# A change to a kernel

A Trainium2 kernel in raw Bass. Each change is traced through the code before it is run; then its result is given, and at the end why.

## The inputs

From the reference program:

~~~python
D_MODEL = 1024
BATCH = 1
SEQ = 512
DEPTH = 1
CHUNK = 64
Q_BLOCK = 128
TOKEN_BLOCK = 128
EPS = 1e-6
SB_HEADS = 8
SB_HEAD_DIM = 64
SB_WIDTH = SB_HEADS * SB_HEAD_DIM
MLA_HEADS = 8
MLA_NOPE_DIM = 64
MLA_ROPE_DIM = 32
MLA_QK_DIM = MLA_NOPE_DIM + MLA_ROPE_DIM
MLA_V_DIM = 64
MLA_Q_RANK = 384
MLA_KV_RANK = 256
MLA_WIDTH = MLA_HEADS * MLA_V_DIM
ROPE_THETA = 10000.0
MIX_WIDTH = SB_WIDTH + MLA_WIDTH
IN_SPLITS = (SB_WIDTH, 2 * SB_WIDTH, 3 * SB_WIDTH,
             3 * SB_WIDTH + MLA_Q_RANK,
             3 * SB_WIDTH + MLA_Q_RANK + MLA_KV_RANK)
IN_PROJ_WIDTH = 3 * SB_WIDTH + MLA_Q_RANK + MLA_KV_RANK + MLA_ROPE_DIM
PEER_HEADS = 8
PEER_N_KEYS = 128
PEER_N_EXPERTS = PEER_N_KEYS * PEER_N_KEYS
PEER_KEY_DIM = 256
PEER_HALF_DIM = PEER_KEY_DIM // 2
PEER_TOPK = 16
HEAD_DIM = 64
N_HEADS = D_MODEL // HEAD_DIM
ML_HEADS = N_HEADS // 4
FOX_HEADS = (N_HEADS - ML_HEADS) // 2
MOBA_HEADS = N_HEADS - ML_HEADS - FOX_HEADS
FOX_W = FOX_HEADS * HEAD_DIM
def setup_inputs(seed=0):
    out = dict(first_inputs(seed))
    for name, value in second_inputs(seed + 1).items():
        if name != "x":
            out[name + "_2"] = value
    return out
def setup_inputs(seed=0):
    import zlib
    import numpy as np
    out = dict(_drawn_inputs(seed))
    spreads = {}
    factors = {'attn_norm': 2.718,
     'cq_norm': 5.819,
     'ckv_norm': 3.772,
     'q_norm': 5.11,
     'k_norm': 5.144,
     'sb_out_norm': 5.322,
     'mla_out_norm': 5.332,
     'ffn_norm': 8.0,
     'peer_w_q': 5.248,
     'peer_sub_keys': 5.24,
     'peer_u': 5.77,
     'peer_v': 5.215,
     'b_ada_2': 7.261,
     'norm1_g_2': 8.0,
     'norm2_g_2': 22.819,
     'fox_f_bias_2': 25.389,
     'fox_q_g_2': 23.049,
     'fox_k_g_2': 25.532,
     'ml_conv_b_2': 64.0,
     'ml_i_bias_2': 64.0,
     'ml_f_bias_2': 43.493,
     'ml_h_g_2': 64.0,
     'moba_q_g_2': 24.601,
     'moba_k_g_2': 22.799,
     'ml_conv_w_2': 6.075}
    for name, (base, spread) in spreads.items():
        noise = np.random.default_rng([zlib.crc32(name.encode()), seed]).standard_normal(out[name].shape)
        drawn = base * np.exp(spread * noise) if base else spread * noise
        out[name] = __import__('jax').numpy.asarray(drawn.astype(out[name].dtype))
    for name, factor in factors.items():
        out[name] = (out[name] * factor).astype(out[name].dtype)
    return out
~~~

## The kernel

This version passes the check below. Parts that the changes do not touch are left out, as marked.

~~~python
from contextlib import ExitStack
import math
import numpy as np
import concourse.bass as bass
import concourse.mybir as mybir
F32 = mybir.dt.float32
F32R = mybir.dt.float32r
BF16 = mybir.dt.bfloat16
I32 = mybir.dt.int32
U32 = mybir.dt.uint32
ALU = mybir.AluOpType
ACT = mybir.ActivationFunctionType
# ... lines 13 to 15 left out
T = 512
TB = T // P
# ... lines 18 to 21 left out
SB_H, HD = 8, 64
# ... lines 23 to 29 left out
ML_H, FOX_H, MOBA_H = 4, 6, 6
SM_H = FOX_H + MOBA_H
# ... lines 32 to 43 left out
def program(nc, a, out):
    with ExitStack() as ctx:
# ... lines 46 to 50 left out
        def sem(name):
            return ctx.enter_context(nc.semaphore(name))
# ... lines 53 to 58 left out
        hT, hT_r = sb_twin("hT", [P, KD, T])
# ... lines 60 to 64 left out
        ones = sb("ones", [P, T])
# ... lines 66 to 71 left out
        GQ, GK = 2, 2 + SM_H
        gains = sb("gains", [P, GK + SM_H])
# ... lines 74 to 81 left out
        def view(start, *dims, of=None):
            n = math.prod(dims)
            assert start + n <= ARENA, (start, dims)
            ap = arena[:, start:start + n] if of is None else of[:, :]
            if len(dims) == 2:
                ap = ap.rearrange("p (a b) -> p a b", b=dims[1])
            if len(dims) == 3:
                ap = ap.rearrange("p (a b c) -> p a b c", b=dims[1], c=dims[2])
            return ap
# ... lines 91 to 125 left out
        def norm_T(tag, src, segments, dst, dstT, gain_cols=None, shift_cols=None, gain_row=None,
# ... lines 127 to 133 left out
            with nc.Block() as block:
# ... lines 135 to 143 left out
                def _(act):
# ... lines 145 to 157 left out
                    for k in range(kt):
                        act.wait_ge(turned, k + 1)
                        o, i = dstT[:, k, :], psum[k % 4][:, 0:nt * P]
                        if shift_cols is not None:
                            ins = nc.scalar.activation(o, i, ACT.Identity, scale=gain_cols(k), bias=shift_cols(k))
# ... lines 163 to 213 left out
        def attention(tag, kind, heads, K, scratch, stage, q_gain, k_gain, v, dst, mask, kbias=None,
# ... lines 215 to 217 left out
            qT, kT = view(s0 + 768, 512), view(s0 + 1280, 512)
# ... lines 219 to 236 left out
            with nc.Block() as block:
# ... lines 238 to 242 left out
                def _(pool):
                    nc.gpsimd.memset(qT[K:, :], 0.0)
                    pool.drain()
                    nc.gpsimd.memset(kT[K:, :], 0.0)
# ... lines 247 to 257 left out
                def _(pe):
# ... lines 259 to 270 left out
                    def score(h, tb):
                        n = width(tb)
                        pe.wait_ge(probs_ready, TB * h + tb + 1)
                        nc.tensor.matmul(s_ps[tb % AHEAD][:, 0:n], qT[:, tb * P:(tb + 1) * P], kT[:, 0:n],
# ... lines 275 to 346 left out
                def _(act):
# ... lines 348 to 364 left out
                    def block_of(h, tb):
                        n, b = width(tb), tb % AHEAD
                        s = s_ps[b][:, 0:n]
                        if kind == "softmax":
                            act.wait_ge(ready_for_exp, TB * h + tb + 1)
                            act.wait_ge(turned, TB * h + tb + 1)
                            nc.scalar.activation(probs[:, b, 0:n], s, ACT.Exp, bias=peak[:, tb:tb + 1],
                                                 accum_out=total[:, tb:tb + 1]).then_inc(probs_ready, 1)
                        elif kind == "mlstm":
                            act.wait_ge(scores, TB * h + tb + 1)
                            act.wait_ge(probs_ready, TB * h + tb + 1)
                            nc.scalar.activation(work[:, b, 0:n], decay_ps[b][:, 0:n], ACT.Exp,
                                                 bias=decay[1](tb, h)).then_inc(half, 1)
                        else:
# ... lines 379 to 384 left out
                            nc.scalar.activation(work[:, b, 0:n], work[:, b, 0:n], ACT.Ln,
                                                 bias=1.0).then_inc(half, 1)
# ... lines 387 to 425 left out
                def _(dve):
# ... lines 427 to 433 left out
                    def prepare(h):
                        if stage:
                            dve.wait_ge(k_turned, h + 1)
                            dve.wait_ge(scores, TB * h)
                            if k_gain is None:
                                nc.vector.tensor_copy(kT[0:K, :], k_ps[0:K, :]).then_inc(k_ready, 1)
                            elif kbias:
                                nc.vector.tensor_scalar(kT[0:K, :], k_ps[0:K, :], k_gain(h), None, ALU.mult)
                                nc.vector.tensor_copy(kT[K:K + 1, :], kbias(h)).then_inc(k_ready, 1)
                            else:
                                nc.vector.tensor_scalar(kT[0:K, :], k_ps[0:K, :], k_gain(h), None,
                                                        ALU.mult).then_inc(k_ready, 1)
                        else:
                            dve.wait_ge(scores, TB * h)
                            nc.vector.tensor_copy(kT[0:K, :], qk_T(h)[1]).then_inc(k_ready, 1)
# ... lines 449 to 530 left out
        GT = 2 * P
        U_RING, V_RING, DIAG, Q_T, SC = 0, R * D, 2 * R * D, 2 * R * D + R * P, 2 * R * D + R * P + 2 * GT
        W_Q = SC + 2 * PH * 2 * PN
# ... lines 534 to 574 left out
        with nc.Block() as block:
# ... lines 576 to 625 left out
            def _(pe):
# ... lines 627 to 629 left out
                for i in range(2):
                    nc.tensor.transpose(psum[0][0:SM_H, P + 8 + i:P + 9 + i], bias_row[0:1, i, 0:SM_H], ident[0:1, 0:1])
# ... lines 632 to 635 left out
            def _(dve):
# ... lines 637 to 664 left out
                nc.vector.tensor_copy(bias_cols[0:SM_H, :], psum[0][0:SM_H, P + 8:P + 10])
# ... lines 666 to 919 left out
        (pads_zeroed, q_turned, k_turned, q_ready, k_ready, scored, logged, ready_for_exp, probs_ready, turned, turned_out,
         summed, stored) = attention_sems
        counts_from_zero(attention_sems)
        UNITS = 4 * SB_H
        class Att:
            pass
        def att_places(group, gap, offsets, sb_kT, mla_kT, sb_qT, mla_qT, s_ps, t_ps, o_ps, k_ps, q_ps, scratch, shared):
# ... lines 927 to 929 left out
            p.kT, p.qT = (sb_kT, mla_kT), (sb_qT, mla_qT)
# ... lines 931 to 938 left out
        def due(p, slot, stage):
            at = slot - p.offsets[stage]
            u = at // p.gap
            return u + p.group * UNITS if at % p.gap == 0 and 0 <= u < UNITS else None
        def head_due(p, slot, lead):
            at = slot + lead
            n = at // (2 * p.gap)
            return n + p.group * UNITS // 2 if at % (2 * p.gap) == 0 and 0 <= n < UNITS // 2 else None
        def head_bufs(p, head):
            kind, h = head // SB_H % 2, head % SB_H
            n = len(p.kT[kind])
            return kind, h, n, p.qT[kind][head % n], p.kT[kind][head % n]
# ... lines 951 to 971 left out
        def copy_q(p, act, head):
# ... lines 973 to 976 left out
            after(act, scored, 2 * (head - n) + 2)
            nc.scalar.activation(qT[0:K, :], p.q_ps[0:K, 0:GT], ACT.Copy,
                                 scale=gains[0:K, 0:1] if kind else float(HD) ** -0.5).then_inc(q_ready, 1)
        def copy_k(p, dve, head):
            kind, h, n, _, kT = head_bufs(p, head)
# ... lines 982 to 984 left out
            after(dve, scored, 2 * (head - n) + 2)
            if kind:
                nc.vector.tensor_scalar(kT[0:K, :], p.k_ps[0:K, 0:p.n_max], gains[0:K, 1:2], None,
                                        ALU.mult).then_inc(k_ready, 1)
            else:
                nc.vector.tensor_copy(kT[0:K, :], p.k_ps[0:K, 0:p.n_max]).then_inc(k_ready, 1)
        def score(p, pe, u):
            kind, h, tb, n = unit_of(p, u)
            _, _, _, qT, kT = head_bufs(p, u // 2)
# ... lines 994 to 998 left out
            nc.tensor.matmul(s[:, 0:n], qT[:, u % 2 * P:(u % 2 + 1) * P], kT[:, 0:n], start=True, stop=False)
            nc.tensor.matmul(s[:, tb * P:n], ident_bf[:, :], (chunk_mask if kind else strict_mask)[:, :], start=False,
                             stop=True).then_inc(scored, 1)
        def log_one_plus(p, act, u):
# ... lines 1003 to 1006 left out
            act.wait_ge(scored, u + 1)
# ... lines 1008 to 1012 left out
            nc.scalar.activation(o, o, ACT.Ln, bias=1.0).then_inc(logged, 1)
        def before_exp(p, dve, u):
            kind, h, tb, n = unit_of(p, u)
            s = p.s_ps[u % len(p.s_ps)][:, 0:n]
            if kind:
                dve.wait_ge(scored, u + 1)
# ... lines 1019 to 1021 left out
            dve.wait_ge(logged, u // UNITS * (UNITS // 2) + u % UNITS + 1)
# ... lines 1023 to 1030 left out
        def exponents(p, act, u):
# ... lines 1032 to 1034 left out
            if kind:
                after(act, stored, u - 1)
                nc.scalar.activation(p.probs[:, 0:n], p.s_ps[u % len(p.s_ps)][:, 0:n], ACT.Exp, bias=peak[:, u % 2:u % 2 + 1],
# ... lines 1038 to 1040 left out
        def turn_probs(p, pe, u):
# ... lines 1042 to 1044 left out
            if p.shared and (u + 1) // 2 + 1 <= UNITS:
# ... lines 1046 to 1054 left out
        def sum_values(p, pe, u):
# ... lines 1056 to 1058 left out
            if p.shared and u // 2 + 2 <= UNITS:
# ... lines 1060 to 1086 left out
        A_SLOTS = range(-3, 2 * UNITS + 8)
# ... lines 1088 to 1238 left out
        BE = B0 + att_b.gap * UNITS + 4
# ... lines 1240 to 1284 left out
        conv_k = view(PROJ_SB + 5632, 2, T)
        log_f, m_i = view(PROJ_SB + 6656, T), view(PROJ_SB + 7168, T)
# ... lines 1287 to 1289 left out
        ss_2, ml_cols = view(SMALL2, 2, 2 * SM_H), view(SMALL2 + 48, 2, 2, ML_H)
# ... lines 1291 to 1295 left out
        class Gates:
            def __init__(self, at, n):
                self.pre, self.t = view(at, GT), view(at + GT, GT)
                self.cum, self.bias, self.top, self.floor = (view(at + 2 * GT + i * n, n) for i in range(4))
        gate_of = [Gates(W_Q, GT), Gates(18432, T)]
# ... lines 1301 to 1333 left out
        g2_pre, g2_log, g2_done, g2_floor = sem("g2_pre"), sem("g2_log"), sem("g2_done"), sem("g2_floor")
        g2_turned, cols_ready = sem("g2_turned"), sem("cols_ready")
        conv_loaded, conv_summed, conv_ready = sem("conv_loaded"), sem("conv_summed"), sem("conv_ready")
# ... lines 1337 to 1340 left out
        row_moved, ones_ready = sem("row_moved"), sem("ones_ready")
# ... lines 1342 to 1360 left out
        def load_w_out_a(sync, i):
            if i < 2:
                sync.wait_ge(in2_summed, 9 + i)
            else:
                sync.wait_ge(stored, 3 * UNITS)
# ... lines 1366 to 1372 left out
        def rms_square(act, g, i):
            act.drain()
            after(act, r2_summed, 2 * g + i)
            nc.scalar.activation(squares_of[g].rearrange("p n d -> p (n d)"), proj2_of[g][:, i, 0:SM_QK],
                                 ACT.Square).then_inc(r2_squared, 1)
        def rms_reduce(dve, g, i):
            dve.wait_ge(r2_squared, 2 * g + i + 1)
            ins = nc.vector.tensor_reduce(ss_2[:, i, :], squares_of[g], AX, ALU.add)
            if i == 1:
                dve.drain()
                both = ss_2.rearrange("p b n -> p (b n)")
                ins = nc.vector.tensor_scalar(both, both, 1.0 / HD, EPS, ALU.mult, ALU.add)
            ins.then_inc(r2_summed, 1)
# ... lines 1386 to 1391 left out
        def rms_scale(dve, g, i):
            dve.wait_ge(r2_ready, g + 1)
            heads = proj2_of[g][:, i, 0:SM_QK].rearrange("p (n d) -> p n d", d=HD)
            nc.vector.tensor_tensor(heads, heads, ss_2[:, i, :].unsqueeze(2).to_broadcast([P, 2 * SM_H, HD]),
                                    ALU.mult).then_inc(r2_scaled, 1)
        def gates_add(dve, g, ps):
            nc.vector.tensor_scalar(gate_of[g].pre[0:NG, :], ps[0:NG, 0:GT], gate_bias[0:NG, 0:1], None, ALU.add)
            nc.vector.tensor_scalar(m_i[MF:MF + ML_H, g * GT:(g + 1) * GT], ps[MF:MF + ML_H, GT:2 * GT],
                                    gate_bias[MF:MF + ML_H, 1:2], None, ALU.add).then_inc(g2_pre, 1)
        def gates_log(act, g):
            pre, t = gate_of[g].pre, gate_of[g].t
# ... lines 1403 to 1407 left out
            nc.scalar.activation(t[0:NG, :], t[0:NG, :], ACT.Ln, bias=1.0).then_inc(g2_log, 1)
        def gates_sum(dve, g):
            w, n, r = gate_of[g], (g + 1) * GT, slice(MF, MF + ML_H)
            dve.wait_ge(places_ready, g + 1)
            nc.vector.tensor_scalar(w.bias[0:SM_H, 0:n], w.bias[0:SM_H, 0:n], bias_cols[0:SM_H, 1:2], None, ALU.mult)
# ... lines 1413 to 1418 left out
            nc.vector.scalar_tensor_tensor(out=w.bias[0:SM_H, 0:n], in0=w.cum[0:SM_H, 0:n], scalar=bias_cols[0:SM_H, 0:1],
                                           in1=w.bias[0:SM_H, 0:n], op0=ALU.mult, op1=ALU.add)
            nc.vector.tensor_tensor(w.bias[r, 0:n], m_i[r, 0:n], w.cum[r, 0:n], ALU.subtract)
            dve.drain()
            nc.vector.tensor_tensor_scan(w.top[r, 0:n], w.bias[r, 0:n], w.bias[r, 0:n], 0.0, ALU.max, ALU.max)
# ... lines 1424 to 1426 left out
            nc.vector.tensor_scalar(w.top[r, 0:n], w.top[r, 0:n], -1.0, None, ALU.mult).then_inc(g2_done, 1)
        def gates_floor(act, g):
            o = gate_of[g].floor[MF:MF + ML_H, g * GT:(g + 1) * GT]
            act.wait_ge(g2_done, g + 1)
            nc.scalar.activation(o, o, ACT.Exp, scale=-1.0).then_inc(g2_floor, 1)
        def gates_turn(pe, g, ps):
            r = slice(MF, MF + ML_H)
            pe.wait_ge(g2_floor, g + 1)
            for i, rows_of in enumerate((gate_of[g].top, gate_of[g].floor)):
# ... lines 1436 to 1454 left out
        def silu(act, g):
# ... lines 1456 to 1461 left out
            nc.scalar.activation(conv_k[:, :, g * GT:(g + 1) * GT], conv_out_of[g][:, 2:4, :], ACT.Silu).then_inc(conv_ready, 1)
# ... lines 1463 to 1468 left out
        def gate_square(act, g):
            act.wait_ge(stored, (3 + g) * UNITS)
# ... lines 1471 to 1494 left out
        def o2_turn(pe, g, k):
            if k == 0:
                pe.wait_ge(stored, (3 + g) * UNITS)
# ... lines 1498 to 1509 left out
                                       start=(k == 0), stop=(k == KD - 1))
            if k == KD - 1:
                ins.then_inc(o2_summed, 1)
        def o2_add(dve, g, b, banks):
            tb = 2 * g + b
            dve.wait_ge(o2_summed, tb + 1)
            dve.wait_ge(g_copied, 1)
            for half in range(2):
                c = slice(half * 512, (half + 1) * 512)
                nc.vector.tensor_tensor(rows[:, tb, c], banks[half][:, :], gate_row[:, c], ALU.mult)
            dve.drain()
            nc.vector.tensor_tensor(x[:, tb, :], x[:, tb, :], rows[:, tb, :], ALU.add).then_inc(o2_added, 1)
        class Att2:
            pass
        def att2_places(g, gap, offsets, q_lead, s_ps, decay_ps, t_ps, o_ps, k_ps, q_ps, qT, kT, probs, probsT, work0, rows_in_k,
                        o_beside_s):
            p = Att2()
            p.o_beside_s = o_beside_s
            p.g, p.gap, p.offsets, p.q_lead, p.n_max = g, gap, offsets, q_lead, GT * (g + 1)
            p.s_ps, p.decay_ps, p.t_ps, p.o_ps, p.k_ps, p.q_ps = s_ps, decay_ps, t_ps, o_ps, k_ps, q_ps
            p.qT, p.kT, p.probs, p.probsT, p.work0, p.rows_in_k = qT, kT, probs, probsT, work0, rows_in_k
            p.U0, p.E0, p.H0, p.L0 = (2 + g) * UNITS, 2 * UNITS + 2 * SM_H * g, UNITS + SM_H * g, UNITS + 2 * ML_H * g
            return p
        def due2(p, slot, stage):
            at = slot - p.offsets[stage]
            return at // p.gap if at % p.gap == 0 and 0 <= at // p.gap < UNITS else None
        def head2_due(p, slot, lead):
            at = slot + lead
            return at // (2 * p.gap) if at % (2 * p.gap) == 0 and 0 <= at // (2 * p.gap) < SM_H else None
        def unit2(p, u):
            tb = 2 * p.g + u % 2
            return u // 2, tb, (tb + 1) * P, u // 2 >= SM_H
        def turn_head2(p, pe, h):
            if h == 0:
                pe.wait_ge(r2_scaled, 2 * p.g + 2)
            pe.wait_ge(q_ready, p.H0 + h)
            pe.wait_ge(k_ready, p.H0 + h)
            for b in range(2):
                ins = nc.tensor.transpose(p.q_ps[0:HD, b * P:(b + 1) * P], proj2_of[p.g][:, b, h * HD:(h + 1) * HD], ident[:, :])
            ins.then_inc(q_turned, 1)
            for tb in range(2 * p.g + 2):
                ins = nc.tensor.transpose(p.k_ps[0:HD, tb * P:(tb + 1) * P],
                                          proj2_of[tb // 2][:, tb % 2, SM_W + h * HD:SM_W + (h + 1) * HD], ident[:, :])
            ins.then_inc(k_turned, 1)
        def copy_q2(p, act, h):
            act.wait_ge(k_turned if p.o_beside_s else q_turned, p.H0 + h + 1)
            act.wait_ge(scored, p.U0 + 2 * (h - len(p.qT)) + 2 if h >= len(p.qT) else p.U0)
            nc.scalar.activation(p.qT[h % len(p.qT)][0:HD, :], p.q_ps[0:HD, 0:GT], ACT.Copy,
                                 scale=gains[0:HD, GQ + h:GQ + h + 1]).then_inc(q_ready, 1)
        def copy_k2(p, engine, scaled, h):
            engine.wait_ge(k_turned, p.H0 + h + 1)
            engine.wait_ge(scored, p.U0 + 2 * (h - len(p.kT)) + 2 if h >= len(p.kT) else p.U0)
            scaled(p.kT[h % len(p.kT)][0:HD, :], p.k_ps[0:HD, 0:p.n_max], gains[0:HD, GK + h:GK + h + 1]).then_inc(k_ready, 1)
        def scaled_dve(out, src, gain):
            return nc.vector.tensor_scalar(out, src, gain, None, ALU.mult)
        def scaled_act(out, src, gain):
            return nc.scalar.activation(out, src, ACT.Copy, scale=gain)
        def score2(p, pe, u):
            h, tb, n, ml = unit2(p, u)
            s = p.s_ps[u % 2][:, 0:n]
            t = slice(u % 2 * P, u % 2 * P + P)
            if u >= 2:
                if unit2(p, u - 2)[3]:
                    pe.wait_ge(ready_for_exp, p.U0 + u - 1)
                else:
                    pe.wait_ge(probs_ready, p.E0 + u - 1)
            if p.o_beside_s and u >= 3:
                pe.wait_ge(stored, p.U0 + u - 2)
            if ml:
                if p.o_beside_s and u > 2 * SM_H:
                    pe.wait_ge(logged, p.L0 + u - 2 * SM_H)
                if h == SM_H:
                    pe.wait_ge(conv_ready, p.g + 1)
                    pe.wait_ge(g2_done, p.g + 1)
                nc.tensor.matmul(s, conv_q_of[p.g][:, h - SM_H, t], conv_k[:, (h - SM_H) // 2, 0:n], start=True, stop=True)
                o, m = p.decay_ps[u % 2][:, 0:n], MF + h - SM_H
                nc.tensor.matmul(o, ident[:, m:m + 1].to_broadcast([P, P]), gate_of[p.g].bias[:, 0:n],
                                 start=True, stop=False)
            else:
                o = s
# ... lines 1590 to 1597 stand in the diff
                    if h == 0:
                        pe.wait_ge(g2_done, p.g + 1)
                    nc.tensor.matmul(s, p.qT[h % len(p.qT)][0:HD, t], p.kT[h % len(p.kT)][0:HD, 0:n], start=True, stop=False)
                    nc.tensor.matmul(s, ident[:, h:h + 1].to_broadcast([P, P]), gate_of[p.g].bias[:, 0:n],
                                     start=False, stop=False)
            nc.tensor.matmul(o[:, tb * P:n], ident_bf[:, :], causal_mask[:, :], start=False, stop=True).then_inc(scored, 1)
        def exp_decay2(p, act, u):
            h, tb, n, ml = unit2(p, u)
            if ml:
                act.wait_ge(scored, p.U0 + u + 1)
                act.wait_ge(ready_for_exp, p.U0 + u)
                act.wait_ge(cols_ready, p.g + 1)
                nc.scalar.activation(p.work0[:, 0:n], p.decay_ps[u % 2][:, 0:n], ACT.Exp,
                                     bias=ml_cols[:, 0, u % 2, h - SM_H:h - SM_H + 1]).then_inc(logged, 1)
        def before_exp2(p, dve, u):
            h, tb, n, ml = unit2(p, u)
            s = p.s_ps[u % 2][:, 0:n]
            if not ml:
                dve.wait_ge(scored, p.U0 + u + 1)
                dve.wait_ge(probs_ready, p.E0 + max(u - 1, 0))
                nc.vector.tensor_reduce(peak[:, u % 2:u % 2 + 1], s, AX, ALU.max, negate=True).then_inc(ready_for_exp, 1)
                return
            dve.wait_ge(logged, p.L0 + u - 2 * SM_H + 1)
            dve.wait_ge(turned, p.U0 + u - 1)
            nc.vector.scalar_tensor_tensor(out=p.probs[u % 2][:, 0:n], in0=s, scalar=HD ** -0.5, in1=p.work0[:, 0:n],
                                           op0=ALU.mult, op1=ALU.mult,
                                           accum_out=total2[:, u % 4:u % 4 + 1]).then_inc(ready_for_exp, 1)
        def exponents2(p, act, u):
            h, tb, n, ml = unit2(p, u)
            if not ml:
                act.wait_ge(ready_for_exp, p.U0 + u + 1)
                act.wait_ge(turned, p.U0 + max(u - 1, 0))
                act.wait_ge(stored, p.U0 + max(u - 3, 0))
                nc.scalar.activation(p.probs[u % 2][:, 0:n], p.s_ps[u % 2][:, 0:n], ACT.Exp, bias=peak[:, u % 2:u % 2 + 1],
                                     accum_out=total2[:, u % 4:u % 4 + 1]).then_inc(probs_ready, 1)
        def turn_probs2(p, pe, u):
            h, tb, n, ml = unit2(p, u)
            if ml:
                pe.wait_ge(ready_for_exp, p.U0 + u + 1)
            else:
                pe.wait_ge(probs_ready, p.E0 + u + 1)
            pe.wait_ge(turned_out, p.U0 + u)
            for j in range(tb + 1):
                ins = nc.tensor.transpose(p.t_ps[:, j * P:(j + 1) * P], p.probs[u % 2][:, j * P:(j + 1) * P], ident[:, :])
            ins.then_inc(turned, 1)
        def copy_probs2(p, engine, copy, u):
            h, tb, n, ml = unit2(p, u)
            engine.wait_ge(turned, p.U0 + u + 1)
            engine.wait_ge(summed, p.U0 + u)
            copy(p.probsT[:, 0:n], p.t_ps[:, 0:n]).then_inc(turned_out, 1)
        def sum_values2(p, pe, u):
            h, tb, n, ml = unit2(p, u)
            pe.wait_ge(turned_out, p.U0 + u + 1)
            pe.wait_ge(stored, p.U0 + u)
            if p.o_beside_s and u + 1 < UNITS:
                if unit2(p, u + 1)[3]:
                    pe.wait_ge(ready_for_exp, p.U0 + u + 2)
                else:
                    pe.wait_ge(probs_ready, p.E0 + u + 2)
            for j in range(tb + 1):
                v = (mvo_of[j // 2][:, j % 2, (h - SM_H) * HD:(h - SM_H + 1) * HD] if ml else
                     proj2_of[j // 2][:, j % 2, SM_QK + h * HD:SM_QK + (h + 1) * HD])
                ins = nc.tensor.matmul(p.o_ps[u % 2], p.probsT[:, j * P:(j + 1) * P], v, start=(j == 0), stop=(j == tb))
            ins.then_inc(summed, 1)
        def store_out2(p, dve, u):
            h, tb, n, ml = unit2(p, u)
            r, t = recip2[:, u % 4:u % 4 + 1], total2[:, u % 4:u % 4 + 1]
            dve.wait_ge(summed, p.U0 + u + 1)
            if ml:
                nc.vector.scalar_tensor_tensor(out=r, in0=t, scalar=-1.0, in1=ml_cols[:, 1, u % 2, h - SM_H:h - SM_H + 1],
                                               op0=ALU.mult, op1=ALU.max)
                dve.drain()
                nc.vector.tensor_tensor(t, t, r, ALU.max)
                dve.drain()
            nc.vector.reciprocal(r, t)
            dve.drain()
            nc.vector.tensor_scalar(rows[:, tb, h * HD:(h + 1) * HD], p.o_ps[u % 2], r, None, ALU.mult).then_inc(stored, 1)
        att2_a = att2_places(0, 3, (0, 1, 2, 3, 4, 5, 7, 8), 2, psum[4:6], [psum[7]] * 2, psum[6],
                             [psum[5][:, GT:GT + HD], psum[4][:, GT:GT + HD]], psum[7][:, GT:], psum[7],
                             [late[:, 1024:1280]], [late[:, 1280:1536]],
# ... lines 1678 to 1682 left out
        Y0 = U2 + 3 * UNITS + 6
# ... lines 1684 to 1755 left out
        def block2_act(act, slot):
# ... lines 1757 to 1771 left out
            if 7 <= slot < 7 + KD:
                k = slot - 7
                act.wait_ge(b_turned, 2 * KD + k + 1)
                nc.scalar.activation(hT_of[0][:, k, :], IN2_BANKS[k % 3][:, 0:GT], ACT.Identity, scale=mod_gain[:, k:k + 1],
                                     bias=mod[:, SH1 + k:SH1 + k + 1]).then_inc(b_copied, 1)
# ... lines 1777 to 1794 left out
            if slot == R0:
                act.wait_ge(q_summed, 4 * PH)
                rms_square(act, 0, 0)
            if slot == R0 + 2:
                rms_square(act, 0, 1)
# ... lines 1800 to 1824 left out
        def block2_dve(dve, slot):
# ... lines 1826 to 1832 left out
            if slot == R0 + 1:
                rms_reduce(dve, 0, 0)
            if slot == R0 + 3:
                rms_reduce(dve, 0, 1)
            if slot == R0 + 5:
                rms_scale(dve, 0, 0)
            if slot == R0 + 6:
                rms_scale(dve, 0, 1)
# ... lines 1841 to 1875 left out
        with nc.Block() as block:
            @block.sync
            def _(sync):
                for Q in range(1, PH + 1):
                    load_w_q(sync, Q)
                sync.wait_ge(stored, 2 * UNITS)
# ... lines 1882 to 1897 left out
            def _(pool):
# ... lines 1899 to 1905 left out
                for i in range(STEPS + 1):
                    for j in range(PK):
                        if i == 2 * PH + 5 and j == 0:
                            pool.wait_ge(q_copied, 2 * PH)
                            pool.wait_ge(sc_summed, 2 * PH)
                            nc.gpsimd.memset(gate_of[0].bias, 0.0)
                            pool.drain()
                            nc.gpsimd.iota(gate_of[0].bias[0:SM_H, :], [[1, GT]], base=0, channel_multiplier=0,
# ... lines 1914 to 1999 left out
            def _(act):
                def share_exp(s):
                    act.wait_ge(best_ready, s + 1)
                    nc.scalar.activation(best_exp, best, ACT.Exp, bias=best_neg, accum_out=best_sum).then_inc(exp_done, 1)
# ... lines 2004 to 2017 left out
                def in_background(slot):
# ... lines 2019 to 2026 left out
                    if slot in (BE, BE + 1):
                        tb = 2 + slot - BE
                        act.wait_ge(stored, 2 * UNITS)
# ... lines 2030 to 2195 left out
                                                ALU.add).then_inc(b_mean, 1)
                    if slot in (N4_0 + 3, N4_0 + 4):
                        tb = 2 + slot - N4_0 - 3
                        dve.wait_ge(b_rstd, 2)
                        nc.vector.scalar_tensor_tensor(out=rows[:, tb, :], in0=x[:, tb, :], scalar=rstd[:, 0, tb:tb + 1],
                                                       in1=ffn_gain[:, :], op0=ALU.mult, op1=ALU.mult).then_inc(b_normed, 1)
                for s in range(AHEAD):
                    for c in range(2):
                        choose_half(s, c)
                    choose_pairs(s)
                    choose_places(s)
                    choose_experts(s)
                for i in range(STEPS + 1):
                    s = i + AHEAD
                    for j in range(PK):
                        if i < STEPS:
                            dot(i, j)
                            if j == PK - 1:
                                dve.drain().then_inc(pre_ready, 1)
                        if i >= 1 and j == 0:
                            weigh(i - 1)
                        if i >= 1 and j in DVE_J:
                            add_value(i - 1, j)
                        if i >= PH + 1 and i % PH == 1 and j == 0:
                            add(i // PH - 1)
                        if s < STEPS:
                            if j in (0, 2):
                                choose_half(s, j // 2)
                            if j == 4:
                                choose_pairs(s)
                            if j == 6:
                                choose_places(s)
                            if j == 8:
                                choose_experts(s)
                        in_background(i * PK + j - B0)
                        block2_dve(dve, i * PK + j - C0)
                add(TB - 1)
        hT_r_late = hT_r[:, :, :].rearrange("p k t -> p (k t)")[:, 2048:4096].rearrange("p (k t) -> p k t", t=GT)
        def h_rows_b(k, b):
            return rows_r[:, 2 + b, k * P:(k + 1) * P], hT_r_late[:, k, b * P:(b + 1) * P]
        def h_all_b(k):
            return rows_r[:, 2:4, k * P:(k + 1) * P], hT_r_late[:, k, :].rearrange("p (b t) -> p b t", t=P)
        def split_h_b(dve, k):
            return split(dve, hT_of[1][:, k, :].rearrange("p (b t) -> p b t", t=P), *h_all_b(k))
        ORDER_B = [8, 9, 2, 3, 4, 5, 6, 7, 0, 1]
        GM = KD * (2 * NG + ML_W)
        raw_at, part_at = (X2, Y2), (0, 6144)
        w_high, w_low = ([{n: view_r(at + d, KD * n) for n in (384, ML_W, 2 * NG + ML_W)} for at in part_at] for d in (3072, 0))
        w_split, loaded_by = sem("w_2_split"), [16 * 5, 16 * 5]
        def width_b(i):
            return 2 * NG + ML_W if ORDER_B[i] == 8 else TILES_2[ORDER_B[i]][1]
        def raw_b(i):
            return view(raw_at[i % 2], KD * width_b(i))
        def parts_b(i, at, n):
            return [of[i % 2][width_b(i)][:, at:at + KD * n].rearrange("p (k n) -> p k n", n=n) for of in (w_high, w_low)]
        def load_b(sync, i):
            t = ORDER_B[i]
            if t == 8:
                sync.wait_ge(gates_zeroed, 3)
                w_g, w_mq = view(raw_at[0], KD, 2 * NG), view(raw_at[0] + KD * 2 * NG, KD, ML_W)
                for c0, n, at in ((FF0, FOX_H, 0), (MF0, ML_H, MF), (MI0, ML_H, NG + MF)):
                    sync.dma_start(w_g[:, :, at:at + n], w_in_2[:, :, c0:c0 + n]).then_inc(w_2_loaded[0], 16)
                sync.dma_start(w_mq, w_in_2[:, :, MQK0:MQK0 + ML_W]).then_inc(w_2_loaded[0], 16)
                return
            after(sync, w_split, i - 1)
            c0, n = TILES_2[t]
            sync.dma_start(raw_b(i).rearrange("p (k n) -> p k n", n=n), w_in_2[:, :, c0:c0 + n]).then_inc(w_2_loaded[i % 2], 16)
        def count_b(i):
            return loaded_by[i % 2] + 16 * (i // 2 + 1 + (3 if i % 2 == 0 else 0))
        def load_first_b(sync):
            for i in range(2):
                load_b(sync, i)
        def zero_gates(pool):
            nc.gpsimd.memset(view(raw_at[0], KD, 2 * NG), 0.0).then_inc(gates_zeroed, 1)
            nc.gpsimd.memset(gate_of[1].bias, 0.0)
            nc.gpsimd.memset(conv_q_of[1], 0.0).then_inc(conv_padded, 1)
            pool.drain()
            nc.gpsimd.iota(gate_of[1].bias[0:SM_H, :], [[1, T]], base=0, channel_multiplier=0,
                           allow_small_or_imprecise_dtypes=True).then_inc(places_ready, 1)
        norm_T("n5_", x, [(0, D)], rows, hT_of[1], gain_cols=lambda k: mod_gain[:, k:k + 1],
# ... lines 2276 to 2287 stand in the diff
            @block.tensor
            def _(pe):
                for i, t in enumerate(ORDER_B):
                    banks = psum[i % 4 * 2:i % 4 * 2 + 2]
                    pe.wait_ge(w_split, i + 1)
                    if i >= 4:
                        pe.wait_ge(in2_copied, S0 + i - 3)
                    at = KD * 2 * NG if t == 8 else 0
                    for j in range(2):
                        for k in range(KD):
                            if t == 8:
                                product(banks[0][0:NG, j * GT:(j + 1) * GT],
                                        [part[:, k, j * NG:(j + 1) * NG] for part in parts_b(i, 0, 2 * NG)], h_all_b(k),
                                        k == 0, k == KD - 1)
                    for j in range(2):
                        for k in range(KD):
                            if t >= 8:
                                ins = product(banks[9 - t][:, j * GT:(j + 1) * GT],
                                              [part[:, k, j * P:(j + 1) * P] for part in parts_b(i, at, ML_W)], h_all_b(k),
                                              k == 0, k == KD - 1)
                            else:
                                n = TILES_2[t][1]
                                ins = product(banks[j][:, 0:n], h_rows_b(k, j), [part[:, k, :] for part in parts_b(i, 0, n)],
                                              k == 0, k == KD - 1)
                    ins.then_inc(in2_summed, 1)
            @block.scalar
            def _(act):
                for i, t in enumerate(ORDER_B):
                    banks = psum[i % 4 * 2:i % 4 * 2 + 2]
                    act.wait_ge(in2_summed, S0 + i + 1)
                    if t < 8:
                        for b in range(2):
                            ins = nc.scalar.copy(proj2_dst(1, t)[:, b, :], banks[b][:, 0:TILES_2[t][1]])
                        ins.then_inc(in2_copied, 1)
                    else:
                        conv_load(act, 1, t - 8, banks[9 - t])
                        act.wait_ge(g2_pre, 2)
                        act.drain().then_inc(in2_copied, 1)
                    if i == 1:
                        gates_log(act, 1)
                    if i == 3:
                        gates_floor(act, 1)
                    if i == 4:
# ... lines 2331 to 2339 stand in the diff
            def _(dve):
                def split_b(i):
                    dve.wait_ge(w_2_loaded[i % 2], count_b(i))
                    if i >= 2:
                        dve.wait_ge(in2_summed, S0 + i - 1)
                    split(dve, raw_b(i), w_high[i % 2][width_b(i)], w_low[i % 2][width_b(i)]).then_inc(w_split, 1)
                nc.vector.tensor_copy(conv_in_of[1][:, :, 0:CONV - 1], conv_tail)
                for i in range(S0):
                    split_b(i)
                    if i == 2:
                        dve.wait_ge(in2_summed, S0 + 1)
                        gates_add(dve, 1, psum[0])
                        gates_sum(dve, 1)
                    if i == 3:
                        for j in range(2):
                            conv_sum(dve, 1, j)
# ... lines 2356 to 2369 stand in the diff
        B_SLOTS = range(-4, 2 * UNITS + 8)
# ... lines 2371 to 2382 stand in the diff
            @block.tensor
            def _(pe):
                gates_turn(pe, 1, psum[3])
                for slot in B_SLOTS:
                    if (u := due2(att2_b, slot, 6)) is not None:
                        if u == 0:
                            pe.wait_ge(cols_ready, 2)
                        sum_values2(att2_b, pe, u)
                    if (u := due2(att2_b, slot, 4)) is not None:
                        turn_probs2(att2_b, pe, u)
                    if (u := due2(att2_b, slot, 0)) is not None:
                        score2(att2_b, pe, u)
                    if (h := head2_due(att2_b, slot, 4)) is not None:
                        turn_head2(att2_b, pe, h)
            @block.scalar
            def _(act):
                for slot in B_SLOTS:
                    if (u := due2(att2_b, slot, 3)) is not None:
                        exponents2(att2_b, act, u)
                    if (u := due2(att2_b, slot, 1)) is not None:
                        exp_decay2(att2_b, act, u)
                    if (h := head2_due(att2_b, slot, 2)) is not None:
                        copy_q2(att2_b, act, h)
            @block.vector
            def _(dve):
                gates_cols(dve, 1, psum[3])
                for slot in B_SLOTS:
                    if (u := due2(att2_b, slot, 7)) is not None:
                        store_out2(att2_b, dve, u)
                    if (u := due2(att2_b, slot, 5)) is not None:
                        copy_probs2(att2_b, dve, nc.vector.tensor_copy, u)
                    if (u := due2(att2_b, slot, 2)) is not None:
                        before_exp2(att2_b, dve, u)
                    if (h := head2_due(att2_b, slot, 2)) is not None:
                        copy_k2(att2_b, dve, scaled_dve, h)
        with nc.Block() as block:
            @block.tensor
            def _(pe):
                def row_tile(k):
                    for b in range(2):
                        o2_step(pe, 1, b, k, psum[2 * b:2 * b + 2], w_out_b[0][:, k, :] if k < 6 else w_out_b[1][:, k - 6, :])
                pe.wait_ge(w_out_loaded, 96)
                for k in range(4):
                    o2_turn(pe, 1, k)
                for k in range(6):
                    pe.wait_ge(y2_copied, KD + k + 1)
                    row_tile(k)
                    if k + 4 < 6:
                        o2_turn(pe, 1, k + 4)
                for k in (6, 7):
                    o2_turn(pe, 1, k)
                for k in (6, 7):
                    pe.wait_ge(y2_copied, KD + k + 1)
                    row_tile(k)
            @block.scalar
            def _(act):
                gate_square(act, 1)
                for k in range(2):
                    o2_copy(act, 1, k)
                gate_rms(act, 1)
                for k in range(2, KD):
                    o2_copy(act, 1, k)
            @block.vector
            def _(dve):
                gate_reduce(dve, 1)
                gate_apply(dve, 1, ml_gain_b)
                for b in range(2):
                    o2_add(dve, 1, b, psum[2 * b:2 * b + 2])
        act_value = ones
        act_high, act_low = view_r(0, KF, T), view_r(KF * T, KF, T)
        GU = 2 * KF * T
        GU_SIZE = 2 * KD * P
        w_gu = [view(GU + i * GU_SIZE, KD * 2, P) for i in range(2)]
        w_gu_parts = [(view_r(GU + (2 + i) * GU_SIZE, KD * 2, P), view_r(GU + i * GU_SIZE, KD * 2, P)) for i in range(2)]
        DN_SLOTS = 4
        w_dn = view(GU + 4 * GU_SIZE, DN_SLOTS, D)
        w_dn_parts = view_r(GU, DN_SLOTS, D), view_r(GU + 4 * GU_SIZE, DN_SLOTS, D)
        silu_g = view(GU + 4 * GU_SIZE + DN_SLOTS * D, 2, T)
        gu_loaded, dn_loaded = [sem("gu_loaded0"), sem("gu_loaded1")], [sem(f"dn_loaded{i}") for i in range(DN_SLOTS)]
        gu_split, gu_summed, silu_ready, act_ready = sem("gu_split"), sem("gu_summed"), sem("silu_ready"), sem("act_ready")
        dn_split, dn_used, dn_added, stored_out = sem("dn_split"), sem("dn_used"), sem("dn_added"), sem("stored_out")
        act_f = view_r(GU + 4 * GU_SIZE + DN_SLOTS * D + 2 * T, 2, 2 * T).rearrange("p s (a t) -> p s a t", a=2)
# ... lines 2465 to 2605 left out
def kernel(**inputs):
# ... lines 2607 to 2616 left out
    out = nc.dram_tensor("out", (1, T, D), F32, kind="ExternalOutput").ap()
# ... lines 2618 to 2620 left out
~~~

## The check

Each version is built for the chip and then run in the instruction-level simulator with its race detector on. The run must end, and the outputs must be finite and agree with the reference within bounds. A version can fail by a data race, a semaphore race, a deadlock, NaN or inf, wrong values, a read of memory that it has not written, or a refusal by the build. The simulator fills memory that was never written with NaN and refuses most reads of bytes that still belong to an earlier tile. The race detector takes semaphore waits and drains, with what follows from them, as order. Queue order serves between TensorE's matmuls and transposes, except in the row-tile case below; on another engine it does not order a compute instruction's write after an earlier compute instruction's read, whatever the distance. It also counts as data races, when nothing orders them, two engines on one PSUM bank and 32-partition quadrant, reads included; two matmuls from different row tiles of one tiling mode into one bank and quadrant; and two Pool instructions in which different Q7 cores both read or both write the same 16 partitions, the cores being counted from each operand's start partition. A wait on an engine's compute instruction covers its earlier compute instructions. Most reads of SBUF or PSUM bytes last written under another tensor's name are refused, padding included.

## Change 1, to the kernel above

~~~diff
--- before.py
+++ after.py
@@ -1590,8 +1590,8 @@
                 pe.wait_ge(q_ready, p.H0 + h + 1)
                 pe.wait_ge(k_ready, p.H0 + h + 1)
                 if p.rows_in_k:
+                    pe.wait_ge(row_moved, 16 * (h + 1))
                     if h == 0:
-                        pe.wait_ge(row_moved, 16 * SM_H)
                         pe.wait_ge(ones_ready, 1)
                     nc.tensor.matmul(s, p.qT[h % len(p.qT)][0:HD + 1, t], p.kT[h % len(p.kT)][0:HD + 1, 0:n], start=True, stop=False)
                 else:
@@ -2276,12 +2276,22 @@
                shift_cols=lambda k: mod[:, SH1 + k:SH1 + k + 1], loads=load_first_b, pool_part=zero_gates,
                parts=split_h_b, tbs=B_TBS)
         S0 = len(TILES_2)
-        kT_b, qT_b = view(0, SM_H, T), view(6144 + 2048, 2, GT)
+        KT_SLOTS = 4
+        kT_b, qT_b = view(20992, KT_SLOTS, T), view(6144 + 2048, 2, GT)
+        def move_row(sync, h):
+            if h < KT_SLOTS:
+                sync.wait_ge(conv_ready, 2)
+                sync.wait_ge(g2_done, 2)
+            else:
+                sync.wait_ge(scored, 3 * UNITS + 2 * (h - KT_SLOTS) + 2)
+            sync.dma_start(kT_b[HD:HD + 1, h % KT_SLOTS, :], gate_of[1].bias[h:h + 1, :]).then_inc(row_moved, 16)
         with nc.Block() as block:
             @block.sync
             def _(sync):
                 for i in range(2, S0):
                     load_b(sync, i)
+                for h in range(KT_SLOTS):
+                    move_row(sync, h)
             @block.gpsimd
             def _(pool):
                 nc.gpsimd.nop()
@@ -2331,9 +2341,9 @@
                         silu(act, 1)
                     if i == 5:
                         rms_square(act, 1, 0)
+                    if i == 6:
+                        rms_square(act, 1, 1)
                     if i == 7:
-                        rms_square(act, 1, 1)
-                    if i == 8:
                         rms_exp(act, 1)
                 gate_sig(act, 1)
             @block.vector
@@ -2356,14 +2366,12 @@
                     if i == 4:
                         for j in range(2, 4):
                             conv_sum(dve, 1, j)
-                    if i == 7:
-                        rms_reduce(dve, 1, 0)
-                    if i == 8:
-                        rms_reduce(dve, 1, 1)
-                for b in range(2):
-                    rms_scale(dve, 1, b)
+                    if i in (6, 7):
+                        rms_reduce(dve, 1, i - 6)
+                    if i in (8, 9):
+                        rms_scale(dve, 1, i - 8)
         att2_b = att2_places(1, 2, (0, 1, 2, 3, 4, 5, 6, 7), 2, psum[0:2], psum[6:8], psum[2], [psum[3][:, 0:HD]] * 2, psum[4], psum[5],
-                             [qT_b[:, i, :] for i in range(2)], [kT_b[:, h, :] for h in range(SM_H)],
+                             [qT_b[:, i, :] for i in range(2)], [kT_b[:, i, :] for i in range(KT_SLOTS)],
                              [view(6144 + i * T, T) for i in range(2)], view(6144 + 2 * T, T), view(6144 + 3 * T, T), True, False)
         w_out_b = [view(X2, 6, D), view(9216, 2, D)]
         ml_gain_b = view(9216 + 2 * D, ML_W)
@@ -2371,12 +2379,12 @@
         with nc.Block() as block:
             @block.sync
             def _(sync):
-                for h in range(SM_H):
-                    sync.dma_start(kT_b[HD:HD + 1, h, :], gate_of[1].bias[h:h + 1, :]).then_inc(row_moved, 16)
                 sync.dma_start(w_out_b[0][:, 0:3, :], w_out_all[:, 0:KFOX, :]).then_inc(w_out_loaded, 16)
                 sync.dma_start(w_out_b[0][:, 3:6, :], w_out_all[:, KFOX + KML:KD, :]).then_inc(w_out_loaded, 16)
                 sync.dma_start(w_out_b[1], w_out_all[:, KFOX:KFOX + KML, :]).then_inc(w_out_loaded, 16)
                 sync.dma_start(ml_gain_b, a["ml_h_g_2"].to_broadcast([P, ML_W])).then_inc(ml_gain_loaded, 16)
+                for h in range(KT_SLOTS, SM_H):
+                    move_row(sync, h)
             @block.gpsimd
             def _(pool):
                 nc.gpsimd.memset(qT_b[HD:HD + 1, :, :], 1.0).then_inc(ones_ready, 1)
~~~

### Trace

1. The diff in order.
 - `score2`: the one wait `row_moved >= 16 * SM_H` at head 0 becomes `row_moved >= 16 * (h + 1)` at every non-ml unit.
 - `kT_b` changes from `view(0, SM_H, T)` to `view(20992, 4, T)`. `move_row` is new: a one-row DMA into partition 64 of slot `h % 4`, incrementing `row_moved` by 16.
 - The projection block's sync queue gains `move_row` for h = 0..3.
 - Scalar: `rms_square(act, 1, 1)` moves from i = 7 to 6, `rms_exp` from 8 to 7.
 - Vector: reductions move to i = 6, 7 and scales to i = 8, 9, inside the loop.
 - `att2_places` gets four kT slots instead of twelve.
 - The attention block's sync queue loads `w_out_b` and the gain first, then issues `move_row` for h = 4..11.

2. Space and shape. SM_H = 12 and T = 512. `kT_b` now covers columns 20992..23040, 2048 columns against 6144 before. `gate_of[1]` starts at 18432: pre and t take 512 columns, then cum is 18944..19456, bias 19456..19968, top to 20480 and floor to 20992. The new buffer begins exactly where the gates end, so the DMA source is not overwritten by it. Source and destination are both `[1, 512]` at legal partitions. X2, Y2, `conv_out_of` and `squares_of` have left-out addresses, so other overlaps of 20992..23040 cannot be settled.

3. Is the DMA source final before the early move? `move_row` for h < 4 waits for `conv_ready >= 2` and `g2_done >= 2`. `gates_sum(dve, 1)` ends with `.then_inc(g2_done, 1)`, and a wait on that covers its earlier writes of `w.bias`. `silu(act, 1)` gives the second `conv_ready` after reading `conv_out_of[1]`. The source is ordered.

4. Can the moved rms calls deadlock? At Scalar i = 5, `rms_square(1, 0)` takes `r2_squared` to 3. Vector at i = 6 runs `split_b(6)`, which waits for `in2_summed >= S0 + 5`, then the reduction waits for 3 and gives `r2_summed` = 3. Scalar at i = 6 needs `in2_summed >= S0 + 7`. Tensor's item 6 needs `w_split >= 7`, already given before the reduction. The second square waits for `r2_summed >= 3`, then gives `r2_squared` = 4. Vector at i = 7 splits item 7 first, then reduces and gives 4. `rms_exp` follows at Scalar i = 7, and Vector at i = 8 splits item 8 before waiting for `r2_ready >= 2`. No cycle appears in these printed waits.

5. Are the Q and K columns present for the earlier square? SM_QK = 2 * 12 * 64 = 1536. The unchanged `rms_square(1, 0)` already reads all those columns at i = 5. Tile copies are made for both b before `in2_copied`, so block 1's columns are equally present at i = 6, and `rms_square` begins with `act.drain()`. The scales at i = 8 and 9 come after both reads: `r2_ready` follows `r2_summed` = 4, which follows both squares. The later copies are of other tiles. This place closes.

6. Four kT slots. `copy_k2` takes `len(p.kT)` = 4. For h = 4 it waits for `scored >= U0 + 2`, with U0 = 3 * UNITS, meaning head 0's two score groups have finished reading slot 0. For h = 11 the count is U0 + 16, the two units of head 7. `move_row` uses the same expression. Rows 0..63 are written by Vector and row 64 by DMA, so these destinations are disjoint. The slot's reuse is ordered for both writers.

7. Does the sync queue block the scores? In the attention block the four large loads carry no semaphore wait, then `move_row(4)` waits for head 0's scores, which need only row 0, issued in the previous block. Head 4's scores need rows through 4. Row h needs only head h - 4, so there is no circular wait.

8. Whose completions meet `row_moved >= 16 * (h + 1)`? The projection block issues
 `for h in range(KT_SLOTS): move_row(sync, h)`.
 All four wait for the same `conv_ready` and `g2_done` values. After the first passes, none waits for the preceding DMA, so moves 0, 1, 2 and 3 can all be in flight on one semaphore. Together they contribute 64.

9. At u = 0, h = 0, the wait is `row_moved >= 16`. Is it tied to DMA 0? The increments are pieces of up to sixteen engine completions per DMA. The Trainium skill's "DMA: Bandwidth & Descriptors" says completion is not FIFO per issuing engine, and that with two DMAs in flight on one semaphore a threshold can be filled by the later one's early engine completions. For instance, eight increments from DMA 0 and eight from DMA 1 meet 16 while part of row 0 is still missing. At h = 1 the threshold of 32 can likewise be filled by DMAs 2 and 3. At h = 3 the value 64 covers the whole first set only if no later move contributes.

10. Does another wait make head 0 safe? `q_ready` and `k_ready` cover Scalar's and Vector's copies of rows 0..63. `ones_ready` covers the Pool memset of row 64 of qT. The `g2_done` wait in the other branch is not taken, since `p.rows_in_k` is true. The printed end of the projection block shows no wait on `row_moved`, and SP leaving the block does not establish that its row moves have landed. The matmul reads `kT[0:HD + 1, 0:n]`, including row 64. Nothing else identifies DMA 0.

11. Middle and last trips. Move 4 follows `scored >= U0 + 2`, and move 5 follows `scored >= U0 + 4`. Neither waits for rows 2 and 3 to have landed, so at h = 2 the threshold of 48 can also draw from 4. At h = 11 the threshold 192 equals all twelve DMAs, 12 * 16, and is unambiguous. The old head-0 wait had that same complete total; the partial thresholds for h = 0..10 are new.

12. Weighing. The rms order and the slot reuse close on the counts above. The unsettled address overlaps depend on unseen lines. The first exposed fault is at the first attention unit: a wait of 16 on a semaphore with four unordered 16-count DMAs outstanding. It can also let a stale row 64 be read, but the more direct fault is a wait that different increments can meet. The forecast is a semaphore race on `row_moved`.

Verdict before the run: it fails with a semaphore race (chance of passing: 8 in 100).

### Result

The version failed with a semaphore race.

~~~text
SemaphoreRace: PE (I-17899) waits for semaphore $220 row_moved >= 16, which can be met by SP (I-17105) (incremented it to 16) and also by SP (I-17114) (incremented it to 64): on hardware the wait may pass after either.
~~~

## Trying a fix

Steps 8 and 9 found this: PE's `row_moved >= 16` can be met by SP's increment to 16 or by its later one to 64, because `move_row` leaves several DMAs outstanding. Each move must follow its predecessor's full count; one wait inside `move_row` also covers step 11's later thresholds.

~~~diff
--- before.py
+++ after.py
@@ -2285,4 +2285,6 @@
             else:
                 sync.wait_ge(scored, 3 * UNITS + 2 * (h - KT_SLOTS) + 2)
+            if h:
+                sync.wait_ge(row_moved, 16 * h)
             sync.dma_start(kT_b[HD:HD + 1, h % KT_SLOTS, :], gate_of[1].bias[h:h + 1, :]).then_inc(row_moved, 16)
         with nc.Block() as block:
~~~

Move h now starts only after `row_moved` reaches 16 * h, so its increment comes after every increment that PE's wait for 16 * h counted. Each threshold therefore names rows 0 to h - 1 exactly. No semaphore is added, and row 4 needs only rows 0 to 3 and head 0's scores, so no cycle arises. The remaining risk is an overlap of columns 20992 to 23040 with a left-out buffer, which the first fault may have hidden. Chance of passing: 80 in 100.

The patched version passed the check.

The run confirms that, with each move waiting for `row_moved >= 16 * h`, no race is left; the patched version was not run on a chip. The patch cures the fault, since move h starts only after all earlier moves have counted in full. It gives up the overlap of the row moves with one another, and keeps the four slots, the early first moves and the moved rms calls. The feared overlap of columns 20992 to 23040 did not show. Following the predecessor's full count is one sufficient order, not the only one: a move issued after PE's wait for the earlier count would also be safe.

## Why change 1 failed

For a wait for at least a count, an increment that it did not count is safe when ordered after the wait, or after the increments that it counted; here neither held. The Trainium skill's "DMA: Bandwidth & Descriptors" says completion is not FIFO per issuing engine. A chip could read row 64 of `kT` before its data lands. Before the change, `16 * SM_H` needed all twelve full increments.

The trace in hindsight. The forecast before the run was right, and steps 8, 9 and 11 decided it. Step 2 left the addresses of X2, Y2, `conv_out_of` and `squares_of` open, and step 4 rested on printed waits without the body of `rms_exp`. The patched version keeps `kT_b` at 20992, the four slots and the moved rms calls, so the check finds no fault in them. Step 6 closed the slot reuse too widely: `scored` orders the reuse after head 0's reads, but those could pass PE's wait before move 0 had landed, so the writes of row 64 by moves 0 and 4 were not ordered until the patch.

To carry over. When one wait for the total of several DMAs is split into per-item waits, check whether another DMA on the same semaphore can be in flight when each partial count is awaited. Check also that each later DMA on that semaphore is issued only after the wait for the earlier count, or after the full increments which that wait counts.
